# A change to a kernel

A Trainium2 kernel in raw Bass. Each change is traced through the code before it is run; then its result is given, and at the end why.

## The inputs

From the reference program:

~~~python
D_MODEL = 1024
BATCH = 1
SEQ = 512
DEPTH = 2
DEC_BATCH = 8
DEC_SEQ = 16
PAST_LEN = 256
CHUNK = 64
WINDOW = 128
WINDOW_CHUNKS = WINDOW // CHUNK
H_A = 8
KV_A = 2
G_A = H_A // KV_A
HD_A = 64
H_B = 8
Q_LORA = 384
KV_LORA = 256
NOPE_B = 64
ROPE_B = 32
HALF_B = ROPE_B // 2
V_B = 64
ROPE_THETA = 10000.0
N_BUCKETS = 32
MAX_DISTANCE = 128
D_FF = int(math.ceil(8 * D_MODEL / 3 / 256)) * 256
EPS = 1e-6
QBLOCK = 128
NEG = -1e30
SPLITS = [H_A * HD_A, KV_A * HD_A, KV_A * HD_A, Q_LORA, KV_LORA, ROPE_B, D_MODEL, D_MODEL]
D_IN = sum(SPLITS)
SPLIT_IDX = [int(i) for i in np.cumsum(SPLITS)[:-1]]
kernel_name = 'hybrid_swa_sink_mla_streaming_step'
_drawn_inputs = setup_inputs
def setup_inputs(seed: int = 0) -> dict:
    key = jax.random.key(seed)
    ks = jax.random.split(key, 24)
    def nrm(i, shape, scale):
        return jax.random.normal(ks[i], shape, jnp.float32) * scale
    wrows = min(WINDOW, PAST_LEN)
    return {
        'x_prompt': nrm(0, (BATCH, SEQ, D_MODEL), 1.0),
        'x_sample': nrm(1, (DEC_BATCH, DEC_SEQ, D_MODEL), 1.0),
        'cache_a_k': nrm(2, (DEPTH, DEC_BATCH, wrows, KV_A, HD_A), 1.0),
        'cache_a_v': nrm(3, (DEPTH, DEC_BATCH, wrows, KV_A, HD_A), 1.0),
        'cache_b_ckv': nrm(4, (DEPTH, DEC_BATCH, PAST_LEN, KV_LORA), 1.0),
        'cache_b_kpe': nrm(5, (DEPTH, DEC_BATCH, PAST_LEN, ROPE_B), 1.0),
        'rel_table': nrm(6, (N_BUCKETS, H_A), 0.5),
        'g_mix': 1.0 + nrm(7, (DEPTH, D_MODEL), 0.01),
        'w_in': nrm(8, (DEPTH, D_MODEL, D_IN), D_MODEL ** -0.5),
        'sink_a': nrm(9, (DEPTH, H_A), 0.5),
        'g_cq': 1.0 + nrm(10, (DEPTH, Q_LORA), 0.01),
        'w_uq': nrm(11, (DEPTH, Q_LORA, H_B * (NOPE_B + ROPE_B)), Q_LORA ** -0.5),
        'g_ckv': 1.0 + nrm(12, (DEPTH, KV_LORA), 0.01),
        'w_ukv': nrm(13, (DEPTH, KV_LORA, H_B * (NOPE_B + V_B)), KV_LORA ** -0.5),
        'w_oa': nrm(14, (DEPTH, H_A * HD_A, D_MODEL), (H_A * HD_A) ** -0.5),
        'w_ob': nrm(15, (DEPTH, H_B * V_B, D_MODEL), (H_B * V_B) ** -0.5),
        'w_out': nrm(16, (DEPTH, D_MODEL, D_MODEL), D_MODEL ** -0.5),
        'g_ffn': 1.0 + nrm(17, (DEPTH, D_MODEL), 0.01),
        'w_gate': nrm(18, (DEPTH, D_MODEL, D_FF), D_MODEL ** -0.5),
        'w_up': nrm(19, (DEPTH, D_MODEL, D_FF), D_MODEL ** -0.5),
        'w_down': nrm(20, (DEPTH, D_FF, D_MODEL), D_FF ** -0.5),
        'g_final': 1.0 + nrm(21, (D_MODEL,), 0.01),
    }
def setup_inputs(seed=0):
    import zlib
    import numpy as np
    out = dict(_drawn_inputs(seed))
    spreads = {}
    factors = {'g_mix': 5.52,
     'sink_a': 64.0,
     'g_cq': 8.0,
     'g_ckv': 5.74,
     'g_ffn': 5.419,
     'g_final': 30.078}
    for name, (base, spread) in spreads.items():
        noise = np.random.default_rng([zlib.crc32(name.encode()), seed]).standard_normal(out[name].shape)
        drawn = base * np.exp(spread * noise) if base else spread * noise
        out[name] = __import__('jax').numpy.asarray(drawn.astype(out[name].dtype))
    for name, factor in factors.items():
        out[name] = (out[name] * factor).astype(out[name].dtype)
    return out
~~~

## The kernel

This version passes the check below. Parts that the changes do not touch are left out, as marked.

~~~python
import math
from contextlib import ExitStack
import numpy as np
import concourse.bass as bass
from concourse import mybir
F32 = mybir.dt.float32
F32R = mybir.dt.float32r
ALU = mybir.AluOpType
ACT = mybir.ActivationFunctionType
AX = mybir.AxisListType
P = 128
D_MODEL, DEPTH = 1024, 2
SEQ, DEC_BATCH, DEC_SEQ, PAST = 512, 8, 16, 256
CHUNK, WINDOW = 64, 128
KV_A, G_A, HD_A = 2, 4, 64
H_B, NOPE, ROPE, V_B = 8, 64, 32, 64
Q_LORA, KV_LORA = 384, 256
D_FF = 2816
N_BUCKETS, MAX_DISTANCE = 32, 128
EPS = 1e-6
NEG = -1e30
T = SEQ + DEC_BATCH * DEC_SEQ
HALF = T // 2
KD = D_MODEL // P
KQ, KC = Q_LORA // P, KV_LORA // P
N_CHUNK = SEQ // CHUNK
N_QT = SEQ // P
QK_B = NOPE + ROPE
SCALE_A, SCALE_B = HD_A**-0.5, QK_B**-0.5
SEEN = PAST - (PAST // CHUNK - 1) * CHUNK
KEYS_A = SEEN + DEC_SEQ
KEYS_B = PAST + DEC_SEQ
REL = 192
FF_PASSES = [8, 8, D_FF // P - 16]
N_IN = 12
GATES = 2 * KD
GATES_A = 1 + N_CHUNK // 2 + DEC_BATCH // 4
GATE_B, GATE_SB = GATES_A, GATES_A + 6
UNIT_UQ = N_IN + GATES_A
UNIT_UKV = UNIT_UQ + 3
UNIT_GB = UNIT_UKV + 2
UNIT_MERGE = UNIT_GB + GATES - GATES_A + 1
UNIT_OUT = UNIT_MERGE + KD
UNIT_FF = UNIT_OUT + KD
UNITS = UNIT_FF + sum(2 * n + KD for n in FF_PASSES)
TILE_UQ = N_IN
UQ_TILES = 2 + H_B // 2
UQ_AT = [(0, 0), (0, KQ), (1, 0), (1, KQ), (2, 0), (2, KQ)]
TILE_UK = TILE_UQ + UQ_TILES
TILE_UV = TILE_UK + H_B // 2
TILE_MERGE = TILE_UV + N_QT
TILE_OUT = TILE_MERGE + 2 * KD
TILE_FF = TILE_OUT + KD
TILES = TILE_FF + sum(2 * n + KD for n in FF_PASSES)
AHEAD_RAW, AHEAD_HI = 4, 2
POOL_Y = (2, 5, 7)
CREDIT = 2
J_A, J_SA, J_B, J_SB = 0, N_CHUNK, N_CHUNK + DEC_BATCH, N_CHUNK + DEC_BATCH + N_QT * H_B
JOBS = J_SB + DEC_BATCH
O_SA, O_B = N_CHUNK, N_CHUNK + DEC_BATCH
O_SB = O_B + N_QT
O_GROUPS = O_SB + DEC_BATCH
assert UNITS % 2 == 0 and TILES % 2 == 0 and UNIT_MERGE % 2 == 0
def gate_part(j):
    if j < J_SA:
        return 1 + j // 2, 4 * (j % 2), 4
    if j < J_B:
        return 1 + N_CHUNK // 2 + (j - J_SA) // 4, 2 * ((j - J_SA) % 4), 2
    if j < J_B + 2 * H_B:
        return GATE_B + 1 + (j - J_B) // 4, 2 * ((j - J_B) % 4), 2
    if j < J_B + 3 * H_B:
        return GATE_B + 5, j - J_B - 2 * H_B, 1
    if j >= J_SB:
        return GATES - 2, j - J_SB, 1
    return None
def gate_started(j):
    part = gate_part(j)
    return part[0] if part and part[1] == 0 else None
def gate_ended(j):
    part = gate_part(j)
    return part[0] if part and part[1] + part[2] == KD else None
def gate_unit(g, block=0):
    if g < GATES_A:
        return N_IN + g
    return UNIT_GB + g - GATES_A + (g > GATE_SB or (g == GATE_SB and block >= KD // 2))
def gate_acc(g):
    return 1 if g in (GATES_A - 1, GATES - 1) else 0
class Signal:
    def __init__(self, sem, per_layer, first=0):
        self.sem, self.per_layer, self.first, self.n, self.base = sem, per_layer, first, 0, None
    def layer(self, l):
        self.base, self.n = l * self.per_layer + self.first, 0
    def fire(self, ins):
        ins.then_inc(self.sem, 1)
        self.n += 1
        return (self.base if self.base is not None else 0) + self.n
    def enter(self, i, each):
        self.kept, self.each, self.at = self.base, each, self.n
        self.base = self.base + i * each
    def leave(self, times):
        assert self.n == self.at + self.each, (self.n - self.at, self.each)
        self.base, self.n = self.kept, self.at + self.each * times
    def done(self):
        assert self.n == self.per_layer, (self.n, self.per_layer)
def build(nc, io):
    with ExitStack() as ctx:
        base = (nc.sbuf_base + 31) // 32 * 32
        arena = [base]
        def at(name, shape, dt, offset):
            return nc.alloc_sbuf_tensor_at(name, shape, dt, offset=offset)
        def keep(name, shape, dt=F32):
            size = 4 * int(np.prod(shape[1:]))
            t = at(name, shape, dt, arena[0])
            arena[0] += (size + 31) // 32 * 32
            return t
        def sem(name):
            return ctx.enter_context(nc.semaphore(name))
# ... lines 118 to 123 left out
        rstd = keep("rstd", [P, T])
        rstd_off = arena[0]
        rstd_q, rstd_c = keep("rstd_q", [P, T]), keep("rstd_c", [P, T])
        sum_off = arena[0]
        sum_x, sum_c = keep("sum_x", [P, T]), keep("sum_c", [P, T])
        sq_off = arena[0]
# ... lines 130 to 139 left out
        oaT, obT = o_all[:, 0:4, :], o_all[:, 4:8, :]
        B0 = A0 + 8 * T * 4
        qB = at("qB", [P, H_B, T], F32, B0)
        qA = at("qA", [P, 4 * T], F32, B0)
        qA_p = qA[:, 0:4 * SEQ].rearrange("p (c j q) -> p c j q", j=4, q=CHUNK)
        qA_s = qA[:, 4 * SEQ:4 * T].rearrange("p (b j q) -> p b j q", j=4, q=DEC_SEQ)
        kT = at("kT", [P, T], F32, B0 + 16 * T)
        vT = at("vT", [P, T], F32, B0 + 20 * T)
        vwin = at("vwin", [P, N_CHUNK, P], F32, B0 + 24 * T)
        cvn = at("cvn", [DEC_SEQ, DEC_BATCH, KV_LORA], F32, B0)
        C0 = B0 + H_B * T * 4
        kB = at("kB", [QK_B, H_B, SEQ], F32, C0)
        cq_hi = at("cq_hi", [P, KQ, T], F32R, C0)
        cq_lo = at("cq_lo", [P, KQ, T], F32R, C0 + KQ * T * 4)
        cq_raw = at("cq_raw", [P, KQ, T], F32, A0 + 4 * T * 4)
        q_lat = at("q_lat", [P, KC, DEC_BATCH, H_B, DEC_SEQ], F32, C0)
        o_lat = at("o_lat", [P, KC, H_B, P], F32, C0 + 8192)
        D0 = C0 + H_B * SEQ * 4
        vB = at("vB", [P, N_QT, SEQ], F32, D0)
        ka_c = at("ka_c", [P, DEC_BATCH, SEEN], F32, D0)
        va_c = at("va_c", [KEYS_A, DEC_BATCH, P], F32, D0 + 2048)
        cb_v = at("cb_v", [P, 4, KC, KV_LORA], F32, D0)
        cb_p = at("cb_p", [ROPE, 4, KEYS_B], F32, rstd_off)
        E0 = D0 + N_QT * SEQ * 4
        ckvT = at("ckvT", [P, KC, T], F32, E0)
        F0 = E0 + KC * T * 4
        c_hi, c_lo = at("c_hi", [P, KC, SEQ], F32R, F0), at("c_lo", [P, KC, SEQ], F32R, F0 + 4096)
        w_ukT = at("w_ukT", [NOPE, H_B, KV_LORA], F32, F0)
        G0 = F0 + 8192
        kpeT = at("kpeT", [P, T], F32, G0)
        H0 = G0 + 4 * T + 512
        probs = at("probs", [P, 2, 512], F32, H0)
        pT = at("pT", [P, 2, 512], F32, H0 + 4096)
        tmp = [at(f"tmp{i}", [P, T], F32, H0 + 4 * T * i) for i in range(3)]
        I0 = H0 + 8192
        w_uv = at("w_uv", [P, KC, H_B * V_B], F32, F0)
        tmp.append(at("tmp3", [P, T], F32, I0))
        cb_t = at("cb_t", [P, 4, KC, KEYS_B], F32, I0)
        q_pe = at("q_pe", [ROPE, DEC_BATCH, H_B, DEC_SEQ], F32, sum_off)
        gate = at("gate", [P, 2, T], F32, sq_off)
        end = I0 + 4 * KC * KEYS_B * 4
        assert end <= nc.sbuf_usable_end, (end, nc.sbuf_usable_end)
        mix_hi, mix_lo = at("mix_hi", [P, KD, T], F32R, A0), at("mix_lo", [P, KD, T], F32R, A0 + KD * T * 4)
        o_hi = at("o_hi", [P, 8, T], F32R, A0 + 2 * KD * T * 4)
        o_lo = at("o_lo", [P, 8, T], F32R, A0 + 3 * KD * T * 4)
        assert A0 + 4 * KD * T * 4 <= H0
        act_hi, act_lo = at("act_hi", [P, KD, T], F32R, A0), at("act_lo", [P, KD, T], F32R, A0 + KD * T * 4)
        table = at("table", [N_BUCKETS, 8], F32, A0)
        onehot = at("onehot", [N_BUCKETS, REL], F32, A0 + 64)
        rel_row = at("rel_row", [8, REL], F32, A0 + 64 + 4 * REL)
        acc = ctx.enter_context(nc.psum_tensor("acc", [P, 2, 2, 512], F32))
        psS = ctx.enter_context(nc.psum_tensor("psS", [P, 2, 512], F32))
        psU = ctx.enter_context(nc.psum_tensor("psU", [P, 2, 512], F32))
# ... lines 193 to 209 left out
        q_stored, q_moved = sem("q_stored"), sem("q_moved")
        acache_loaded, heads_loaded = sem("acache_loaded"), sem("w_uk_loaded")
        bcache_loaded = [sem(f"bcache_loaded{s}") for s in range(4)]
        bvalues_loaded = [sem(f"bvalues_loaded{s}") for s in range(4)]
        uv_loaded = sem("w_uv_loaded")
        s_newcols = sem("newcols_ready")
        s_vprep, s_vprep_c = sem("vprep_done"), sem("vprep_copied")
        s_sprep, s_sprep_c = sem("sprep_done"), sem("sprep_copied")
        s_spread, s_kcopy = sem("kpe_spread"), sem("odd_keys_copied")
        s_qpe = sem("q_pe_copied")
        s_scored, s_maxed, s_exped, s_probs = sem("scored"), sem("maxed"), sem("exped"), sem("probs_ready")
        s_turned, s_pT, s_pv, s_o = sem("probs_turned"), sem("pT_copied"), sem("pv_done"), sem("o_copied")
        s_obs, s_obs_c = sem("ob_sample_done"), sem("ob_sample_copied")
        s_ohi, s_osplit = sem("o_hi_ready"), sem("o_split_ready")
        s_sig, s_mix, s_silu, s_act = sem("gate_tanh_done"), sem("mix_ready"), sem("silu_done"), sem("act_ready")
        gate_full, s_gate_evac = sem("gate_full"), sem("gate_evacuated")
        gates_stored = [sem("gates_stored0"), sem("gates_stored1")]
        gates_in = [sem("gates_back0"), sem("gates_back1")]
        s_y, s_y_pool, s_xg = sem("y_ready"), sem("y_ready_pool"), sem("x_times_g")
# ... lines 229 to 231 left out
        def window_bank(s, g):
            return psS[:, g, :] if s == 0 else acc[:, 1, g, :]
        def score_bank(j):
            return psS[:, j % 2, :] if j % 4 < 2 else acc[:, 1, j % 2, :]
        def acc2(m):
            return acc[:, m % 2, :, 0:HALF]
        def two(ap):
            return ap.rearrange("p (a b) -> p a b", a=2)
        def free3(ap):
            return ap.rearrange("p (a b) -> p a b", b=P)
        def wait_alone(engine, sem_, value):
            engine.wait_ge(sem_, value)
            engine.sem_inc(waits_counted, 1)
        block = ctx.enter_context(nc.Block())
        @block.sync
        def _(sp):
# ... lines 248 to 255 left out
            def load(n, slot):
                sp.wait_ge(s_w_hi, n - 1)
                sp.wait_ge(s_w_lo, n - 1)
                sp.dma_start(w_raw[:, slot, :], io["w"][n]).then_inc(w_loaded[slot], 16)
            def loads(l, first, count):
                with sp.Fori(0, count // 2) as i:
                    for s in range(2):
                        load(l * UNITS + i * 2 + (first + s), s)
# ... lines 264 to 281 left out
            with sp.Fori(0, DEPTH) as l:
# ... lines 283 to 287 left out
                def store_gate(g):
                    sp.wait_ge(s_sig, l * GATES + (g + 1))
                    sp.dma_start(io["gates"][l * GATES + g], gate[:, g % 2, :]).then_inc(gates_stored[g % 2], 16)
                for n in range(N_IN + 2, UNIT_UQ + 3):
# ... lines 292 to 294 left out
                    if n == N_IN + 6:
# ... lines 296 to 300 left out
                        sp.dma_start(io["new_ckv"][l], ckvT[:, :, :]).then_inc(new_out, 16)
                        sp.dma_start(io["new_kpe"][l], kpeT[NOPE:QK_B, :]).then_inc(new_out, 16)
                for n in range(UNIT_UQ + 3, UNIT_GB + 2):
                    load(l * UNITS + n, n % 2)
# ... lines 305 to 308 left out
                    elif n == UNIT_UQ + 4:
                        sp.wait_ge(new_out, l * 64 + 64)
                        sp.wait_ge(q_stored, l * 32 + 32)
                        for half in range(2):
                            sp.dma_start(qB[NOPE + 16 * half:NOPE + 16 * (half + 1), :, :],
                                         io["turned"][l, half].rearrange("(h i) t -> i h t", i=16)).then_inc(q_moved, 16)
                    if n == UNIT_GB:
                        sp.wait_ge(acc_full, l * TILES + TILE_UK)
                        sp.dma_start(kB[NOPE:QK_B, :, :], kpeT[NOPE:QK_B, 0:SEQ].unsqueeze(1).to_broadcast([ROPE, H_B, SEQ])
                                     ).then_inc(s_spread, 16)
                sp.wait_ge(s_evac, l * TILES + (CREDIT + TILE_MERGE))
                sp.dma_start(w_ukT[:, :, :], io["w_ukT"][l]).then_inc(heads_loaded, 16)
                for n in range(UNIT_GB + 2, UNIT_MERGE - 1):
                    load(l * UNITS + n, n % 2)
                    if n - 3 >= UNIT_GB:
                        store_gate(n - 3 - UNIT_GB + GATES_A)
                for b in range(DEC_BATCH):
                    s = b % 4
                    if b >= 4:
                        sp.wait_ge(s_scored, l * JOBS + (J_SB + b - 3))
                    sp.dma_start(cb_t[:, s, :, 0:PAST], io["cb_t"][l * DEC_BATCH + b]).then_inc(bcache_loaded[s], 16)
                    sp.dma_start(cb_p[:, s, 0:PAST], io["cb_p"][l * DEC_BATCH + b]).then_inc(bcache_loaded[s], 16)
                    if b == 0 or b >= 4:
                        sp.wait_ge(s_pv, l * JOBS + (J_SB + b - 3 if b else J_SB))
                    sp.dma_start(cb_v[:, s, :, :], io["cb_v"][l * DEC_BATCH + b]).then_inc(bvalues_loaded[s], 16)
                    if b == 3:
                        sp.wait_ge(s_sprep, l * 8 + 4)
                        sp.dma_start(w_uv[:, :, :], io["w_uv"][l]).then_inc(uv_loaded, 16)
                        load(l * UNITS + (UNIT_MERGE - 1), 1)
                store_gate(GATES - 3)
                load(l * UNITS + UNIT_MERGE, 0)
                load(l * UNITS + (UNIT_MERGE + 1), 1)
                store_gate(GATES - 2)
                def gates_back(c):
                    if c == 0:
                        sp.wait_ge(s_obs, l + 1)
                    elif c >= 2:
                        wait_alone(sp, s_mix, l * KD + (c - 1))
                    for q in range(2):
                        sp.wait_ge(gates_stored[q], l * (8 * GATES) + 16 * (c + 1))
                        sp.dma_start(tmp[2 * (c % 2) + q][:, :], io["gates"][l * GATES + (2 * c + q)]).then_inc(gates_in[c % 2], 16)
# ... lines 350 to 368 left out
        def _(pool):
# ... lines 370 to 378 left out
            pool.wait_ge(s_sqrt, DEPTH * 4 + 1)
            pool.wait_ge(dve_chain, PROLOGUE_CHAIN + DEPTH * N_CHAIN + 1)
            for n, k in enumerate(POOL_Y):
                pool.wait_ge(s_xg, n + 1)
                pool.tensor_tensor(xT[:, k, :], xT[:, k, :], rstd[:, :], ALU.mult).then_inc(s_y_pool, 1)
        @block.scalar
        def _(act):
            sqr, sqt = Signal(s_sq, 5 + 2 * KD, KD), Signal(s_sqrt, 4)
            def high(l, k, i=None, each=0):
                slot, pair = k % 2, k // 2
                loaded = l * (16 * UNITS // 2) + 16 * (pair + 1)
                used = l * UNITS + k
                if i is not None:
                    loaded, used = loaded + i * (8 * each), used + i * each
                act.wait_ge(w_loaded[slot], loaded)
                act.wait_ge(w_started, used)
                act.activation(w_hi[:, slot, :], w_raw[:, slot, :], ACT.Copy).then_inc(s_w_hi, 1)
            def root(l, k, src, dst, n):
                act.activation(warm[:, :], eps[:, :], ACT.Sqrt).then_inc(s_warm, 1)
                act.wait_ge(stat_done, l * 4 + (k + 1))
                sqt.fire(act.activation(two(dst[:, :]), src[:, :, 0:HALF], ACT.Sqrt, bias=eps[:, 0:1], scale=1.0 / n))
# ... lines 400 to 411 left out
            def exps(l, j, parts, width, src, with_sink):
                act.wait_ge(s_maxed, l * JOBS + (j + 1))
                s = j % 2
                for i in range(parts):
                    last = act.activation(width(probs, s, i), src(i), ACT.Exp, bias=nm[:, s, i:i + 1],
                                          accum_out=den[:, s, i:i + 1])
                if with_sink:
                    last = act.activation(se[:, s, 0:parts], sd[:, s, 0:parts], ACT.Exp)
                last.then_inc(s_exped, 1)
            def turn(l, j, pieces):
                act.wait_ge(s_turned, l * JOBS + (j + 1))
                for rows, cols in pieces:
                    last = act.activation(pT[0:rows, j % 2, cols], psT[0:rows, cols], ACT.Copy)
                last.then_inc(s_pT, 1)
            def out_copy(l, j, dst, src):
                act.wait_ge(s_pv, l * JOBS + (j + 1))
                act.activation(dst, src, ACT.Copy).then_inc(s_o, 1)
            def exp_a(l, j):
                if j < J_SA:
                    lo = CHUNK if j == 0 else 0
                    part = lambda t, s, i: free3(t[:, s, :])[:, i, lo:]
                    exps(l, j, 4, part, lambda i: part(probs, j % 2, i), True)
                else:
                    part = lambda t, s, i: t[:, s, 0:KEYS_A]
                    exps(l, j, 1, part, lambda i: probs[:, j % 2, 0:KEYS_A], True)
            def turn_a(l, j):
                rows = CHUNK if j == 0 else P
                turn(l, j, [(rows, slice(0, 512))] if j < J_SA else [(KEYS_A, slice(0, P))])
            def out_a(l, j):
                if j < J_SA:
                    c = j
                    out_copy(l, j, oaT[:, :, c * CHUNK:(c + 1) * CHUNK],
                             psO[:, 0:4 * CHUNK].rearrange("p (j q) -> p j q", q=CHUNK))
                else:
                    t0 = SEQ + (j - J_SA) * DEC_SEQ
                    out_copy(l, j, oaT[:, :, t0:t0 + DEC_SEQ],
                             psO[:, 0:4 * DEC_SEQ].rearrange("p (j q) -> p j q", q=DEC_SEQ))
            def exp_b(l, j):
                s = j % 2
                nk = KEYS_B if j >= J_SB else ((j - J_B) // H_B + 1) * P
                exps(l, j, 1, lambda t, s, i: t[:, s, 0:nk], lambda i: score_bank(j)[:, 0:nk], False)
            def turn_b(l, j):
                if j < J_SB:
                    turn(l, j, [(P, slice(0, ((j - J_B) // H_B + 1) * P))])
                else:
                    turn(l, j, [(P, slice(0, PAST)), (DEC_SEQ, slice(PAST, PAST + P))])
            def out_b(l, j):
                if j < J_SB:
                    t, h = divmod(j - J_B, H_B)
                    if h == H_B - 1:
                        out_copy(l, j, obT[:, :, t * P:(t + 1) * P], free3(psO))
                else:
                    b = j - J_SB
                    out_copy(l, j, o_lat[:, :, :, b * DEC_SEQ:(b + 1) * DEC_SEQ],
                             psO[:, 0:KC * P].rearrange("p (a h q) -> p a h q", a=KC, q=DEC_SEQ))
            def sigmoid(l, g):
                act.wait_ge(s_gate_evac, l * GATES + (g + 1))
                act.activation(gate[:, g % 2, :], gate[:, g % 2, :], ACT.Tanh, scale=0.5).then_inc(s_sig, 1)
            def jobs(l, first, last, exp, turn, out, lead):
                exp(l, first)
                for j in range(first, last):
                    if j + 1 < last:
                        exp(l, j + 1)
                    if j == first and lead == GATE_B:
                        high(l, gate_unit(lead) + 1)
                    turn(l, j)
                    if j == first:
                        sigmoid(l, lead)
                    else:
                        out(l, j - 1)
                        if gate_ended(j - 1) is not None:
                            sigmoid(l, gate_ended(j - 1))
                    if gate_started(j) is not None:
                        high(l, gate_unit(gate_started(j)) + 1)
                out(l, last - 1)
                if gate_ended(last - 1) is not None:
                    sigmoid(l, gate_ended(last - 1))
            with act.Fori(0, DEPTH) as l:
# ... lines 490 to 522 left out
                for t, (u, block_) in enumerate(UQ_AT):
                    if block_ == 0:
                        high(l, UNIT_UQ + u + 1)
                    if t >= 2:
                        act.wait_ge(acc_full, l * TILES + (TILE_UQ + t + 1))
                        act.activation(two(qB[0:NOPE, 2 * (t - 2) + 1, :]), acc2(t)[NOPE:P], ACT.Copy,
                                       scale=SCALE_B).then_inc(s_nope, 1)
                high(l, UNIT_UKV + 1)
                for c in range(H_B // 2):
                    act.wait_ge(acc_full, l * TILES + (TILE_UK + c + 1))
                    act.activation(kB[0:NOPE, 2 * c + 1, :], acc[NOPE:P, c % 2, 0, :], ACT.Copy).then_inc(s_kcopy, 1)
                high(l, UNIT_GB)
                jobs(l, J_B, J_SB, exp_b, turn_b, out_b, GATE_B)
                high(l, gate_unit(GATE_SB) + 1)
                for r in range(8):
                    if r == 4:
                        high(l, gate_unit(GATE_SB) + 2)
                    act.wait_ge(s_sprep, l * 8 + (r + 1))
                    if r < 4:
                        v = bank[r].rearrange("p (a h b q) -> p a h b q", a=KC, h=2, q=DEC_SEQ)
                        for a in range(KC):
                            last = act.activation(q_lat[:, a, :, 2 * r:2 * r + 2, :].rearrange("p b h q -> p h b q"),
                                                  v[:, a], ACT.Copy)
                        last.then_inc(s_sprep_c, 1)
                    else:
                        act.activation(cvn[:, 2 * (r - 4):2 * (r - 3), :],
                                       bank[r - 4][0:DEC_SEQ].rearrange("p (b n) -> p b n", b=2), ACT.Copy).then_inc(s_sprep_c, 1)
                jobs(l, J_SB, JOBS, exp_b, turn_b, out_b, GATE_SB)
                act.wait_ge(s_obs, l + 1)
                act.activation(obT[:, :, SEQ:T], free3(psS[:, 0, :]), ACT.Copy).then_inc(s_obs_c, 1)
                act.wait_ge(s_obs_c, l + 1)
                for k in range(8):
                    act.activation(o_hi[:, k, :], o_all[:, k, :], ACT.Copy).then_inc(s_ohi, 1)
                    if k == 3:
                        high(l, UNIT_MERGE)
# ... lines 558 to 608 left out
        def _(pe):
            def unit_ready(n):
                pe.wait_ge(s_w_lo, n + 1)
            def tile_free(m):
                pe.wait_ge(s_evac, m + 1)
            def reduce_sum(src, dst):
                for half in range(2):
                    last = pe.matmul(dst[:, half, 0:HALF], ones[:, :], src[:, half * HALF:(half + 1) * HALF],
                                     start=True, stop=True)
                last.then_inc(stat_done, 1)
# ... lines 619 to 676 left out
            def score_b(l, j):
# ... lines 678 to 685 left out
                else:
                    b = j - J_SB
                    cs = b % 4
                    pe.wait_ge(bcache_loaded[cs], l * (32 * DEC_BATCH // 4) + 32 * (b // 4 + 1))
                    pe.wait_ge(s_newcols, l * DEC_BATCH + (b + 1))
                    out = score_bank(j)[:, 0:KEYS_B]
                    for a in range(KC):
                        pe.matmul(out, q_lat[:, a, b, :, :], cb_t[:, cs, a, :], start=a == 0, stop=False,
                                  skip_group_check=True)
                    last = pe.matmul(out, q_pe[:, b, :, :], cb_p[:, cs, :], start=False, stop=True, skip_group_check=True)
                last.then_inc(s_scored, 1)
            def turn_b(l, j):
                pe.wait_ge(s_probs, l * JOBS + (j + 1))
                if j >= 1:
                    pe.wait_ge(s_pT, l * JOBS + j)
                s = j % 2
                n = (j - J_B) // H_B + 1 if j < J_SB else KC
                for i in range(n):
                    last = pe.transpose(psT[:, i * P:(i + 1) * P], probs[:, s, i * P:(i + 1) * P], ident[:, :])
                if j >= J_SB:
                    last = pe.transpose(psT[0:DEC_SEQ, PAST:PAST + P], probs[:, s, PAST:KEYS_B], ident[:, :])
                last.then_inc(s_turned, 1)
            def pv_b(l, j):
                pe.wait_ge(s_pT, l * JOBS + (j + 1))
                s = j % 2
                if j < J_SB:
# ... lines 712 to 715 left out
                    for i in range(t + 1):
                        last = pe.matmul(psO[r, (h // 2) * P:(h // 2 + 1) * P], vB[:, i, h * V_B:(h + 1) * V_B],
                                         pT[:, s, i * P:(i + 1) * P], start=i == 0, stop=i == t, skip_group_check=True)
                else:
                    b = j - J_SB
                    pe.wait_ge(bvalues_loaded[b % 4], l * (16 * DEC_BATCH // 4) + 16 * (b // 4 + 1))
                    if b > 0:
                        pe.wait_ge(s_o, l * O_GROUPS + (O_SB + b))
                    for a in range(KC):
                        out = psO[:, a * P:(a + 1) * P]
                        for i in range(KC):
                            pe.matmul(out, cb_v[:, b % 4, i, a * P:(a + 1) * P], pT[:, s, i * P:(i + 1) * P],
                                      start=i == 0, stop=False, skip_group_check=True)
                        last = pe.matmul(out, cvn[:, b, a * P:(a + 1) * P], pT[0:DEC_SEQ, s, PAST:PAST + P],
                                         start=False, stop=True, skip_group_check=True)
                last.then_inc(s_pv, 1)
            def gate_blocks(l, g, blocks):
                if blocks[0] == 0:
                    if g > 0:
                        pe.wait_ge(s_gate_evac, l * GATES + (g if gate_acc(g) == gate_acc(g - 1) else g - 1))
                for k in blocks:
                    slot = gate_unit(g, k) % 2
                    new = k == 0 or gate_unit(g, k) != gate_unit(g, k - 1)
                    if new:
                        unit_ready(l * UNITS + gate_unit(g, k))
                    whi, wlo = w_hi[:, slot, k * P:(k + 1) * P], w_lo[:, slot, k * P:(k + 1) * P]
                    for w, x, s0, s1 in ((whi, h_hi, k == 0, False), (whi, h_lo, False, False), (wlo, h_hi, False, k == KD - 1)):
                        for half in range(2):
                            last = pe.matmul(acc[:, gate_acc(g), half, 0:HALF], w, x[:, k, half * HALF:(half + 1) * HALF],
                                             start=s0, stop=s1)
                            if new:
                                last.then_inc(w_started, 1)
                                new = False
                if blocks[-1] == KD - 1:
                    last.then_inc(gate_full, 1)
            def jobs(l, first, last, score, turn, pv, ahead, lead, blocks):
                for j in range(first, first + ahead):
                    score(l, j)
                gate_blocks(l, lead, blocks)
                if first == J_SB:
                    pe.wait_ge(s_sprep_c, l * 8 + 8)
                turn(l, first)
                for j in range(first, last):
                    if j + ahead < last:
                        score(l, j + ahead)
                    g, k, n = gate_part(j) or (0, 0, 0)
                    before = (n + 1) // 2 if k else 0
                    if before:
                        gate_blocks(l, g, range(k, k + before))
                    pv(l, j)
                    if n > before:
                        gate_blocks(l, g, range(k + before, k + n))
                    if j + 1 < last:
                        turn(l, j + 1)
            def pair(l, i, unit, tile_, hi, lo, n_k, last_wait=None):
                for s in range(2):
                    u, m = l * UNITS + (unit + s), l * TILES + (tile_ + s)
                    if i is not None:
                        u, m = u + i * 2, m + i * 2
                    unit_ready(u)
                    tile_free(m)
                    passes(tile_ + s, s, [(k, hi[:, k, :], lo[:, k, :]) for k in range(n_k)], True, last_wait)
# ... lines 778 to 808 left out
            with pe.Fori(0, DEPTH) as l:
# ... lines 810 to 890 left out
                for r in range(4):
                    for a in range(KC):
                        for hh in range(2):
                            h = 2 * r + hh
                            col = (2 * a + hh) * P
                            last = pe.matmul(bank[r][:, col:col + P], w_ukT[:, h, a * P:(a + 1) * P], qB[0:NOPE, h, SEQ:T],
                                             start=True, stop=True, skip_group_check=True)
                    last.then_inc(s_sprep, 1)
                gate_blocks(l, GATE_SB, range(4, 6))
                pe.wait_ge(s_qpe, l + 1)
                for r in range(4):
                    pe.wait_ge(s_sprep_c, l * 8 + (r + 1))
                    for bb in range(2):
                        for a in range(KC):
                            t0 = SEQ + (2 * r + bb) * DEC_SEQ
                            col = (2 * bb + a) * P
                            last = pe.transpose(bank[r][0:DEC_SEQ, col:col + P], ckvT[:, a, t0:t0 + DEC_SEQ], ident[:, :])
                    last.then_inc(s_sprep, 1)
                pe.wait_ge(s_sprep_c, l * 8 + 6)
                jobs(l, J_SB, JOBS, score_b, turn_b, pv_b, 3, GATE_SB, range(6, KD))
# ... lines 911 to 951 left out
        def _(dve):
            sig = {}
            def signal(name, s, per, first=0):
                sig[name] = Signal(s, per, first)
                return sig[name]
# ... lines 957 to 974 left out
            def then(s, ins, alone=False):
                v = s.fire(ins)
                if alone:
                    wait_alone(dve, s.sem, v)
                else:
                    dve.wait_ge(s.sem, v)
            def fill(l, m):
                dve.wait_ge(acc_full, l * TILES + (m + 1))
            def split(src, hi, lo, s):
                then(chain, dve.tensor_copy(hi, src))
                then(s, dve.tensor_tensor(lo, src, hi, ALU.subtract))
# ... lines 986 to 1010 left out
            def invert(l, k, t, alone=False):
                dve.wait_ge(s_sqrt, l * 4 + (k + 1))
                then(chain, dve.reciprocal(t[:, :], t[:, :]), alone)
            def add_square(l, k, i, total, s):
                dve.wait_ge(s_sq, l * (5 + 2 * KD) + (KD + k + 1))
                then(s, dve.tensor_tensor(total[:, :], total[:, :], sq[:, i % 2, :], ALU.add))
            def after(v):
                dve.wait_ge(dve_chain, v)
# ... lines 1019 to 1058 left out
            def lat_step(l, a, b):
                def keys(j):
                    return KEYS_B if j >= J_SB else ((j - J_B) // H_B + 1) * P
                if a is not None:
                    if J_SB <= a < JOBS - 3:
                        new_columns(l, a + 3 - J_SB)
                    dve.wait_ge(s_scored, l * JOBS + (a + 1))
                    if a < J_SB:
                        hidden = chain.fire(dve.memset(score_bank(a)[0:CHUNK, keys(a) - CHUNK:keys(a)], NEG))
                if b is not None:
                    sb = b % 2
                    dve.wait_ge(s_exped, l * JOBS + (b + 1))
                    inverted = chain.fire(dve.reciprocal(rd[:, sb, 0:1], den[:, sb, 0:1]))
                if a is not None:
                    if a < J_SB:
                        after(hidden)
                    mxd.fire(dve.tensor_reduce(nm[:, a % 2, 0:1], score_bank(a)[:, 0:keys(a)], AX.X, ALU.max, negate=True))
                if b is not None:
                    after(inverted)
                    v = probs[:, sb, 0:keys(b)]
                    prb.fire(dve.tensor_scalar(v, v, rd[:, sb, 0:1], None, ALU.mult))
            def new_columns(l, b):
                s, t0 = b % 4, SEQ + b * DEC_SEQ
                if b >= 4:
                    dve.wait_ge(s_scored, l * JOBS + (J_SB + b - 3))
                then(chain, dve.tensor_copy(cb_t[:, s, :, PAST:KEYS_B], ckvT[:, :, t0:t0 + DEC_SEQ]))
                then(newc, dve.tensor_copy(cb_p[:, s, PAST:KEYS_B], kpeT[NOPE:QK_B, t0:t0 + DEC_SEQ]))
            def gate_out(l, g):
                dve.wait_ge(gate_full, l * GATES + (g + 1))
                if g >= 2:
                    dve.wait_ge(gates_stored[g % 2], l * (8 * GATES) + 16 * (g // 2))
                then(gev, dve.tensor_tensor(two(gate[:, g % 2, :]), acc2(gate_acc(g)), two(rstd[:, :]), ALU.mult))
            def jobs(l, first, last, step, lead):
                step(l, first, None)
                for j in range(first, last):
                    step(l, j + 1 if j + 1 < last else None, j)
                    if j == first:
                        gate_out(l, lead)
                    elif gate_ended(j - 1) is not None:
                        gate_out(l, gate_ended(j - 1))
                if gate_ended(last - 1) is not None:
                    gate_out(l, gate_ended(last - 1))
            with dve.Fori(0, DEPTH) as l:
# ... lines 1102 to 1104 left out
                for j in range(KQ):
                    fill(l, j)
                    then(evac, dve.tensor_tensor(two(cq_raw[:, j, :]), acc2(j), two(rstd[:, :]), ALU.mult))
                    if j > 0:
                        add_square(l, j, j, sum_c, csum if j == KQ - 1 else chain)
                for j in range(KC):
                    m = KQ + j
# ... lines 1112 to 1117 left out
                fill(l, m)
                r, rs = slice(NOPE, QK_B), slice(QK_B, P)
                then(evac, dve.tensor_tensor(two(tmp[0][NOPE:P, :]), acc2(m)[NOPE:P], two(rstd[NOPE:P, :]), ALU.mult))
                then(chain, dve.tensor_tensor(tmp[1][r, :], tmp[0][r, :], rope_cos[r, :], ALU.mult))
# ... lines 1122 to 1129 left out
                for j in range(4):
# ... lines 1131 to 1133 left out
                    for dst, half, t0, t1, q, sg in ((qA_p[:, 0:cut, j, :], 0, 0, HALF, CHUNK, chain),
                                                     (qA_p[:, cut:, j, :], 1, 0, SEQ - HALF, CHUNK, chain),
                                                     (qA_s[:, :, j, :], 1, SEQ - HALF, HALF, DEC_SEQ, evac)):
                        then(sg, dve.tensor_tensor(
                            dst, acc[:, m % 2, half, t0:t1].rearrange("p (c q) -> p c q", q=q),
                            rstd[:, half * HALF + t0:half * HALF + t1].rearrange("p (c q) -> p c q", q=q), ALU.mult))
                    if j < KC:
                        then(ckr, dve.scalar_tensor_tensor(ckvT[:, j, :], ckvT[:, j, :], g_ckv[:, l, j:j + 1], rstd_c[:, :],
                                                           ALU.mult, ALU.mult))
                        split(ckvT[:, j, 0:SEQ], c_hi[:, j, :], c_lo[:, j, :], csp)
                    for k in ((), (0,), (1, 2), ())[j]:
                        then(chain, dve.scalar_tensor_tensor(cq_raw[:, k, :], cq_raw[:, k, :], g_cq[:, l, k:k + 1],
                                                             rstd_q[:, :], ALU.mult, ALU.mult))
                        split(cq_raw[:, k, :], cq_hi[:, k, :], cq_lo[:, k, :], cqr)
                dve.wait_ge(bias_loaded, 16 * 16)
                jobs(l, J_A, J_B, window_step, 0)
                for half in range(2):
                    m = TILE_UQ + half
                    fill(l, m)
                    then(chain, dve.scalar_tensor_tensor(two(tmp[2 * half][:, :]), acc2(m), SCALE_B, two(rope_cos[:, :]),
                                                         ALU.mult, ALU.mult))
                    then(evac, dve.scalar_tensor_tensor(two(tmp[2 * half + 1][:, :]), acc2(m), rope_sign[:, 0:1],
# ... lines 1156 to 1159 left out
                for c in range(H_B // 2):
                    m = TILE_UQ + 2 + c
                    fill(l, m)
                    then(evac, dve.tensor_scalar(two(qB[0:NOPE, 2 * c, :]), acc2(m)[0:NOPE], SCALE_B, None, ALU.mult))
                for c in range(H_B // 2):
                    m = TILE_UK + c
                    fill(l, m)
                    then(evac, dve.tensor_copy(kB[0:NOPE, 2 * c, :], acc[0:NOPE, m % 2, 0, :]))
                for t in range(N_QT):
                    m = TILE_UV + t
                    fill(l, m)
                    then(evac, dve.tensor_copy(vB[:, t, :], acc[:, m % 2, 0, :]))
                jobs(l, J_B, J_SB, lat_step, GATE_B)
                then(qpe, dve.tensor_copy(q_pe[:, :, :, :].rearrange("p b h q -> p h b q"),
                                          qB[r, :, SEQ:T].rearrange("p h (b q) -> p h b q", q=DEC_SEQ)))
                dve.wait_ge(s_pv, l * JOBS + J_SB)
                for b in range(3):
                    new_columns(l, b)
                jobs(l, J_SB, JOBS, lat_step, GATE_SB)
                for k in range(8):
                    dve.wait_ge(s_ohi, l * 8 + (k + 1))
                    osp.fire(dve.tensor_tensor(o_lo[:, k, :], o_all[:, k, :], o_hi[:, k, :], ALU.subtract))
                gate_out(l, GATES - 1)
                wait_alone(dve, s_osplit, l * 8 + 8)
                with dve.Fori(0, KD // 2) as i:
                    each = {"evac": 4, "mix": 2, "chain": 4}
                    for name, n in each.items():
                        sig[name].enter(i, n)
                    for cc in range(2):
                        pair = tmp[2 * cc:2 * cc + 2]
                        dve.wait_ge(gates_in[cc], l * (16 * KD) + i * 32 + 32)
                        for q in range(2):
                            dve.wait_ge(acc_full, l * TILES + i * 4 + (TILE_MERGE + 2 * cc + q + 1))
                            then(evac, dve.scalar_tensor_tensor(two(pair[q][:, :]), two(pair[q][:, :]), 1.0, acc2(q),
                                                                ALU.add, ALU.mult))
                        then(chain, dve.tensor_tensor(pair[0][:, :], pair[0][:, :], pair[1][:, :], ALU.add))
                        hi = mix_hi[:, bass.ds(i * 2 + cc, 1), :].rearrange("p a t -> p (a t)")
                        lo = mix_lo[:, bass.ds(i * 2 + cc, 1), :].rearrange("p a t -> p (a t)")
                        then(chain, dve.tensor_scalar(hi, pair[0][:, :], 0.5, None, ALU.mult))
                        then(mix, dve.scalar_tensor_tensor(lo, pair[0][:, :], 0.5, hi, ALU.mult, ALU.subtract))
                    for name in each:
                        sig[name].leave(KD // 2)
                def residual(c, m, k_sq, g):
                    fill(l, m)
                    then(evac, dve.tensor_tensor(two(xT[:, c, :]), acc2(m), two(xT[:, c, :]), ALU.add),
                         alone=g is None and c == KD - 1)
                    if g is None:
                        return
                    then(chain, dve.tensor_scalar(h_hi[:, c, :], xT[:, c, :], g, None, ALU.mult))
                    if c > 0:
                        add_square(l, k_sq, c, sum_x, xsum if c == KD - 1 else chain)
                    then(hr, dve.scalar_tensor_tensor(h_lo[:, c, :], xT[:, c, :], g, h_hi[:, c, :], ALU.mult, ALU.subtract))
# ... lines 1212 to 1215 left out
                for p, n in enumerate(FF_PASSES):
                    with dve.Fori(0, n) as i:
# ... lines 1218 to 1224 left out
                        dve.wait_ge(s_silu, l * (D_FF // P) + i + (silus + 1))
                        then(chain, dve.tensor_tensor(tmp[1][:, :], tmp[0][:, :], tmp[1][:, :], ALU.mult))
                        hi = act_hi[:, bass.ds(i, 1), :].rearrange("p a t -> p (a t)")
                        lo = act_lo[:, bass.ds(i, 1), :].rearrange("p a t -> p (a t)")
                        then(chain, dve.tensor_scalar(hi, tmp[1][:, :], 1.0, None, ALU.mult))
                        then(actr, dve.tensor_tensor(lo, tmp[1][:, :], hi, ALU.subtract))
                        for name in each:
# ... lines 1232 to 1242 left out
                    assert s.n == s.per_layer, (name, s.n, s.per_layer)
            dve.wait_ge(s_sqrt, DEPTH * 4 + 1)
            end_ = chain.first + DEPTH * N_CHAIN
            dve.reciprocal(rstd[:, :], rstd[:, :]).then_inc(dve_chain, 1)
            dve.wait_ge(dve_chain, end_ + 1)
            for k in range(KD):
                if k not in POOL_Y:
                    dve.scalar_tensor_tensor(xT[:, k, :], xT[:, k, :], g_norm[:, 2 * DEPTH, k:k + 1], rstd[:, :],
                                             ALU.mult, ALU.mult).then_inc(s_y, 1)
N_CHAIN = 281
PROLOGUE_CHAIN = 2 * KD - 2
def _rel_onehot():
    rel = np.arange(REL) - (WINDOW - 1)
    nb = N_BUCKETS // 2
    exact = nb // 2
    n = np.abs(rel)
    nf = np.maximum(n, 1).astype(np.float32)
    large = exact + (np.log(nf / np.float32(exact)) / np.float32(math.log(MAX_DISTANCE / exact))
                     * np.float32(nb - exact)).astype(np.int32)
    bucket = np.where(rel > 0, nb, 0) + np.where(n < exact, n, np.minimum(large, nb - 1))
    return (bucket[None, :] == np.arange(N_BUCKETS)[:, None]).astype(np.float32)
def _rope_tables():
    pos = np.concatenate([np.arange(SEQ), np.tile(PAST + np.arange(DEC_SEQ), DEC_BATCH)]).astype(np.float32)
    half = ROPE // 2
    inv = np.float32(10000.0) ** (-np.arange(half, dtype=np.float32) / half)
    ang = (inv.astype(np.float32)[:, None] * pos[None, :]).astype(np.float32)
    cos, sin = np.tile(np.cos(ang), (H_B, 1)), np.tile(np.sin(ang), (H_B, 1))
    sign = np.ones((P, 1), np.float32)
    sign[6 * half:7 * half] = -1
    return cos, sin * sign, (sign * SCALE_B).astype(np.float32)
def _weight_units(w_in, w_uq, w_ukv, w_oa, w_ob, w_out, w_gate, w_up, w_down):
    units = np.zeros((DEPTH * UNITS + AHEAD_RAW, P, KD, P), np.float32)
    cut = np.cumsum([0, 512, 128, 128, Q_LORA, KV_LORA, ROPE, D_MODEL, D_MODEL])
    swap = np.r_[ROPE // 2:ROPE, 0:ROPE // 2]
    for l in range(DEPTH):
        n = l * UNITS
# ... lines 1279 to 1330 left out
def _rows(v, k):
    v = v.reshape(*v.shape[:-1], k, P)
    return np.ascontiguousarray(np.moveaxis(v, -1, 0))
def kernel(x_prompt, x_sample, cache_a_k, cache_a_v, cache_b_ckv, cache_b_kpe, rel_table, g_mix, w_in, sink_a,
# ... lines 1335 to 1374 left out
    io = {k: nc.dram_tensor(f"in_{k}", v.shape, F32, kind="ExternalInput").ap() for k, v in arrays.items()}
    io |= {k: nc.dram_tensor(f"out_{k}", v, F32, kind="ExternalOutput").ap() for k, v in outs.items()}
    io["rel_rows"] = nc.dram_tensor("rel_rows", (8, CHUNK * REL), F32, kind="Internal").ap()
    io["turned"] = nc.dram_tensor("turned", (DEPTH, 2, P, T), F32, kind="Internal").ap()
    io["gates"] = nc.dram_tensor("gates", (DEPTH * GATES, P, T), F32, kind="Internal").ap()
# ... lines 1380 to 1382 left out
    def split(v):
        return v[..., :SEQ], v[..., SEQ:].reshape(*v.shape[:-1], DEC_BATCH, DEC_SEQ)
# ... lines 1385 to 1399 left out
~~~

## The check

Each version is built for the chip and then run in the instruction-level simulator with its race detector on. The run must end, and the outputs must be finite and agree with the reference within bounds. A version can fail by a data race, a semaphore race, a deadlock, NaN or inf, wrong values, a read of memory that it has not written, or a refusal by the build. The simulator fills memory that was never written with NaN and refuses most reads of bytes that still belong to an earlier tile.

## Change 1, to the kernel above

~~~diff
--- before.py
+++ after.py
@@ -146,7 +146,7 @@
         kT = at("kT", [P, T], F32, B0 + 16 * T)
         vT = at("vT", [P, T], F32, B0 + 20 * T)
         vwin = at("vwin", [P, N_CHUNK, P], F32, B0 + 24 * T)
-        cvn = at("cvn", [DEC_SEQ, DEC_BATCH, KV_LORA], F32, B0)
+        cvn = at("cvn", [P, DEC_BATCH, KV_LORA], F32, B0)
         C0 = B0 + H_B * T * 4
         kB = at("kB", [QK_B, H_B, SEQ], F32, C0)
         cq_hi = at("cq_hi", [P, KQ, T], F32R, C0)
@@ -159,7 +159,7 @@
         ka_c = at("ka_c", [P, DEC_BATCH, SEEN], F32, D0)
         va_c = at("va_c", [KEYS_A, DEC_BATCH, P], F32, D0 + 2048)
         cb_v = at("cb_v", [P, 4, KC, KV_LORA], F32, D0)
-        cb_p = at("cb_p", [ROPE, 4, KEYS_B], F32, rstd_off)
+        cb_p = at("cb_p", [P, 4, KEYS_B], F32, rstd_off)
         E0 = D0 + N_QT * SEQ * 4
         ckvT = at("ckvT", [P, KC, T], F32, E0)
         F0 = E0 + KC * T * 4
@@ -175,7 +175,7 @@
         w_uv = at("w_uv", [P, KC, H_B * V_B], F32, F0)
         tmp.append(at("tmp3", [P, T], F32, I0))
         cb_t = at("cb_t", [P, 4, KC, KEYS_B], F32, I0)
-        q_pe = at("q_pe", [ROPE, DEC_BATCH, H_B, DEC_SEQ], F32, sum_off)
+        q_pe = at("q_pe", [P, DEC_BATCH, H_B, DEC_SEQ], F32, sum_off)
         gate = at("gate", [P, 2, T], F32, sq_off)
         end = I0 + 4 * KC * KEYS_B * 4
         assert end <= nc.sbuf_usable_end, (end, nc.sbuf_usable_end)
@@ -216,7 +216,7 @@
         s_vprep, s_vprep_c = sem("vprep_done"), sem("vprep_copied")
         s_sprep, s_sprep_c = sem("sprep_done"), sem("sprep_copied")
         s_spread, s_kcopy = sem("kpe_spread"), sem("odd_keys_copied")
-        s_qpe = sem("q_pe_copied")
+        s_qpe, s_cvn_zero = sem("q_pe_copied"), sem("new_values_cleared")
         s_scored, s_maxed, s_exped, s_probs = sem("scored"), sem("maxed"), sem("exped"), sem("probs_ready")
         s_turned, s_pT, s_pv, s_o = sem("probs_turned"), sem("pT_copied"), sem("pv_done"), sem("o_copied")
         s_obs, s_obs_c = sem("ob_sample_done"), sem("ob_sample_copied")
@@ -327,7 +327,7 @@
                     if b >= 4:
                         sp.wait_ge(s_scored, l * JOBS + (J_SB + b - 3))
                     sp.dma_start(cb_t[:, s, :, 0:PAST], io["cb_t"][l * DEC_BATCH + b]).then_inc(bcache_loaded[s], 16)
-                    sp.dma_start(cb_p[:, s, 0:PAST], io["cb_p"][l * DEC_BATCH + b]).then_inc(bcache_loaded[s], 16)
+                    sp.dma_start(cb_p[0:ROPE, s, 0:PAST], io["cb_p"][l * DEC_BATCH + b]).then_inc(bcache_loaded[s], 16)
                     if b == 0 or b >= 4:
                         sp.wait_ge(s_pv, l * JOBS + (J_SB + b - 3 if b else J_SB))
                     sp.dma_start(cb_v[:, s, :, :], io["cb_v"][l * DEC_BATCH + b]).then_inc(bvalues_loaded[s], 16)
@@ -545,7 +545,9 @@
                                                   v[:, a], ACT.Copy)
                         last.then_inc(s_sprep_c, 1)
                     else:
-                        act.activation(cvn[:, 2 * (r - 4):2 * (r - 3), :],
+                        if r == 4:
+                            act.wait_ge(s_cvn_zero, l + 1)
+                        act.activation(cvn[0:DEC_SEQ, 2 * (r - 4):2 * (r - 3), :],
                                        bank[r - 4][0:DEC_SEQ].rearrange("p (b n) -> p b n", b=2), ACT.Copy).then_inc(s_sprep_c, 1)
                 jobs(l, J_SB, JOBS, exp_b, turn_b, out_b, GATE_SB)
                 act.wait_ge(s_obs, l + 1)
@@ -726,7 +728,7 @@
                         for i in range(KC):
                             pe.matmul(out, cb_v[:, b % 4, i, a * P:(a + 1) * P], pT[:, s, i * P:(i + 1) * P],
                                       start=i == 0, stop=False, skip_group_check=True)
-                        last = pe.matmul(out, cvn[:, b, a * P:(a + 1) * P], pT[0:DEC_SEQ, s, PAST:PAST + P],
+                        last = pe.matmul(out, cvn[:, b, a * P:(a + 1) * P], pT[:, s, PAST:PAST + P],
                                          start=False, stop=True, skip_group_check=True)
                 last.then_inc(s_pv, 1)
             def gate_blocks(l, g, blocks):
@@ -1082,7 +1084,7 @@
                 if b >= 4:
                     dve.wait_ge(s_scored, l * JOBS + (J_SB + b - 3))
                 then(chain, dve.tensor_copy(cb_t[:, s, :, PAST:KEYS_B], ckvT[:, :, t0:t0 + DEC_SEQ]))
-                then(newc, dve.tensor_copy(cb_p[:, s, PAST:KEYS_B], kpeT[NOPE:QK_B, t0:t0 + DEC_SEQ]))
+                then(newc, dve.tensor_copy(cb_p[0:ROPE, s, PAST:KEYS_B], kpeT[NOPE:QK_B, t0:t0 + DEC_SEQ]))
             def gate_out(l, g):
                 dve.wait_ge(gate_full, l * GATES + (g + 1))
                 if g >= 2:
@@ -1170,8 +1172,11 @@
                     fill(l, m)
                     then(evac, dve.tensor_copy(vB[:, t, :], acc[:, m % 2, 0, :]))
                 jobs(l, J_B, J_SB, lat_step, GATE_B)
-                then(qpe, dve.tensor_copy(q_pe[:, :, :, :].rearrange("p b h q -> p h b q"),
+                then(chain, dve.memset(q_pe[:, :, :, :].rearrange("p b h q -> p (b h q)"), 0.0))
+                then(qpe, dve.tensor_copy(q_pe[0:ROPE, :, :, :].rearrange("p b h q -> p h b q"),
                                           qB[r, :, SEQ:T].rearrange("p h (b q) -> p h b q", q=DEC_SEQ)))
+                dve.wait_ge(s_sprep, l * 8 + 4)
+                dve.memset(cvn[:, :, :].rearrange("p b n -> p (b n)"), 0.0).then_inc(s_cvn_zero, 1)
                 dve.wait_ge(s_pv, l * JOBS + J_SB)
                 for b in range(3):
                     new_columns(l, b)
@@ -1249,7 +1254,7 @@
                 if k not in POOL_Y:
                     dve.scalar_tensor_tensor(xT[:, k, :], xT[:, k, :], g_norm[:, 2 * DEPTH, k:k + 1], rstd[:, :],
                                              ALU.mult, ALU.mult).then_inc(s_y, 1)
-N_CHAIN = 281
+N_CHAIN = 282
 PROLOGUE_CHAIN = 2 * KD - 2
 def _rel_onehot():
     rel = np.arange(REL) - (WINDOW - 1)
~~~

### Trace

1. The diff, hunk by hunk.
- `cvn`: `[16, 8, 256]` becomes `[128, 8, 256]` at `B0`.
- `cb_p`: `[32, 4, 272]` becomes `[128, 4, 272]` at `rstd_off`.
- `q_pe`: `[32, 8, 8, 16]` becomes `[128, 8, 8, 16]` at `sum_off`.
- New semaphore `s_cvn_zero`.
- Sync: the cache load writes `cb_p[0:ROPE, s, 0:PAST]`.
- Scalar: waits `s_cvn_zero >= l + 1` at `r == 4`; the copy writes `cvn[0:DEC_SEQ, ...]`.
- `pv_b`: the last matmul reads `pT[:, s, 256:384]` and all 128 rows of `cvn`.
- `new_columns`: writes `cb_p[0:ROPE, s, 256:272]`.
- Vector: memset of `q_pe` on `chain`, copy into `q_pe[0:ROPE]`, wait on `s_sprep`, memset of `cvn` that increments `s_cvn_zero`.
- `N_CHAIN` 281 to 282.

2. Space and shapes. All three tensors are placed with `at`, and bytes per partition stay 8192, 4352 and 4096, so `end` is unchanged. In `score_b`, the unchanged line `pe.matmul(out, q_pe[:, b, :, :], cb_p[:, cs, :], start=False, stop=True, ...)` now contracts over 128 partitions on both operands into 128 x 272 outputs. In `pv_b`, `cvn[:, b, a*P:(a+1)*P]` and `pT[:, s, 256:384]` are both 128 x 128. The memsets are fp32 SBUF writes on the Vector engine over contiguous dims. Every operand is legal.

3. Who writes `cb_p[32:128]` before `score_b` reads it? The writers under that name are the DMA `cb_p[0:ROPE, s, 0:PAST]` and the copy `cb_p[0:ROPE, s, PAST:KEYS_B]`. `q_pe` and `cvn` each get a memset; `cb_p` gets none. The first read is `score_b(l=0, j=J_SB=48)`: `b = 0`, `cs = 0`, bytes 0 to 1088 from `rstd_off` on partitions 0 to 127. Partitions 32 to 127 are read under the name `cb_p` and never written under it.

4. What do those bytes hold? `rstd_off` is the start of `rstd_q` (640 x 4 = 2560 bytes), followed by `rstd_c`. Slots of `cb_p` are 1088 bytes: slot 0 is 0 to 1088, slot 1 to 2176, both inside `rstd_q`; slot 2 is 2176 to 3264 and crosses into `rstd_c`; slot 3 is 3264 to 4352, inside `rstd_c`, which ends at 5120. Both are read on all 128 partitions earlier in the layer (`rstd_q[:, :]`, `rstd_c[:, :]` in the `scalar_tensor_tensor` lines), so they hold finite reciprocals. The arithmetic is therefore harmless: `q_pe[32:128]` is zero and zero times a finite value adds zero, so neither NaN nor a wrong value follows. The access itself is the fault: the bytes were last written as `rstd_q` and `rstd_c`, and the simulator refuses most reads of bytes that still belong to an earlier tile. This happens at `b = 0` of layer 0 on every schedule, and again for `b = 3` (slot 3) and `b = 7` (slot 3).

5. Is that read also unordered against the writers of `rstd_q`? `invert` ends with `then(chain, dve.reciprocal(...))`, a completion wait on the Vector engine earlier in the layer, and `score_b` waits `s_newcols >= l*8 + b + 1`, fired later by the same engine. In the other direction, layer 1 rewrites `rstd_q` through `root`, after `stat_done`, which a later matmul fires; the Trainium skill, "PSUM — Partial Sum Buffer", states that matmuls start and complete in program order. No race here.

6. The memset of `q_pe` over `sum_x` and part of `sum_c` (4096 bytes against 2560 + 2560). It follows `jobs(l, J_B, J_SB, ...)`, whose last step is `gate_out(l, gate_ended(47))` if any; `gate_part(47)` is None, so the previous Vector instruction is `prb.fire(tensor_scalar)` on `probs`, other bytes. Are the old readers of `sum_c` done? `reduce_sum` fires `stat_done`, `root` waits on it and fires `s_sqrt`, and `invert` waits on `s_sqrt` before the normalisation lines. For `sum_x`, `rstd` has been used since `fill(l, 0)`. `then(chain, ...)` makes the copy into `q_pe[0:ROPE]` wait for the memset's completion, and `pe.wait_ge(s_qpe, l + 1)` covers both. One added `chain` fire per layer matches 281 + 1 = 282.

7. The memset of `cvn` over `qB`. 8192 bytes cover heads 0 to 2 and columns 0 to 127 of head 3 (8192 − 7680 = 512 bytes), all partitions. Readers: the four `s_sprep` groups read `qB[0:NOPE, h, SEQ:T]`, closed by `dve.wait_ge(s_sprep, l * 8 + 4)` (4 in layer 0, 12 in layer 1); the earlier score matmuls complete before these. The Vector copy reads `qB[r, :, SEQ:T]` on partitions 64 to 95, closed by `then(qpe, ...)`. The Scalar copies at `r = 4..7` wait on `s_cvn_zero`, and `pv_b` stands behind `pe.wait_ge(s_sprep_c, l * 8 + 8)`.

8. Does the new wait close a cycle? `s_sprep` reaches 4 after the `w_ukT` matmuls; the waits just before them are left out. `s_qpe` fires before the new Vector wait. Transposes for `r = 0..3` need `s_sprep_c` 1 to 4 only, given before the Scalar wait on `s_cvn_zero`. `gate_blocks(l, GATE_SB, range(4, 6))` needs `s_w_lo`, whose producer is left out; `high` at `r == 4` precedes the new wait. `s_cvn_zero` has one increment per layer, values 1 and 2. The printed lines form no cycle.

9. `pT[16:128, s, 256:384]` in `pv_b`. `turn_b` writes only rows 0 to 15 there for sample jobs. Jobs 46 and 47 have `(j - 16) // 8 + 1 = 4`, so `turn` wrote `pT[0:128, j % 2, 0:512]` under the name `pT` in both slots, with finite probabilities, multiplied now by zero rows of `cvn`. `tmp[1]` and `tmp[2]` overlap `pT` (offsets 4096 to 8192), but `gates_back(0)` writes them only after `s_obs`. `pv_b` waits `s_pT >= l*JOBS + j + 1`, which counts those earlier copies too. This read is sound, and it comes after step 3's.

10. Weighing. The padded rows of `q_pe` and `cvn` are cleared and ordered, the counts agree, and the build has no new ground for refusal in the printed operands. `cb_p[32:128]` is the one padded region with no writer of its own; values stay finite and correct, so the outcome turns on the simulator's ownership rule for aliased tensors. The forecast is a refused read of bytes still belonging to `rstd_q`, at the rope matmul of `score_b` for job 48 in layer 0.

Verdict before the run: it reads memory that it has not written, or goes out of bounds (chance of passing: 24 in 100).

### Result

The version read memory that it had not written, or went out of bounds.

~~~text
RuntimeError: Attempt to read data for sbuf tensor cb_p_97 (id: 54) accessed memory that's potentially conflicting with
  - rstd_q_61 (line 110, 
~~~

## Trying a fix

Steps 3 and 4 found it: `cb_p_97` is the padded `cb_p`, and `rstd_q_61` is the tensor at the same `rstd_off`; the message is cut after `line 110`. A repair must write `cb_p[32:128]` in each layer, before the first `newc`, clear of the cache DMAs' rows.

~~~diff
--- before.py
+++ after.py
@@ -1174,4 +1174,6 @@
                 jobs(l, J_B, J_SB, lat_step, GATE_B)
                 then(chain, dve.memset(q_pe[:, :, :, :].rearrange("p b h q -> p (b h q)"), 0.0))
+                then(chain, dve.memset(cb_p[ROPE:2 * ROPE, :, :].rearrange("p s n -> p (s n)"), 0.0))
+                then(chain, dve.memset(cb_p[2 * ROPE:P, :, :].rearrange("p s n -> p (s n)"), 0.0))
                 then(qpe, dve.tensor_copy(q_pe[0:ROPE, :, :, :].rearrange("p b h q -> p h b q"),
                                           qB[r, :, SEQ:T].rearrange("p h (b q) -> p h b q", q=DEC_SEQ)))
@@ -1255,5 +1257,5 @@
                     dve.scalar_tensor_tensor(xT[:, k, :], xT[:, k, :], g_norm[:, 2 * DEPTH, k:k + 1], rstd[:, :],
                                              ALU.mult, ALU.mult).then_inc(s_y, 1)
-N_CHAIN = 282
+N_CHAIN = 284
 PROLOGUE_CHAIN = 2 * KD - 2
 def _rel_onehot():
~~~

The two memsets cover partitions 32 to 127 of all four slots and complete before `new_columns` fires `s_newcols`, which `score_b` awaits. The DMAs write partitions 0 to 31 only, so neither order races. Two fires make the count 284. The remaining risk is a left-out wait tied to the old count, or a fault in the `cvn` or `pT` reads that this one hid; both look unlikely. Chance of passing: 84 in 100.

The patched version passed the check.

The run confirms that writing rows 32 to 127 cures the fault and that 284 fits; it does not prove either memset necessary alone, and the patched version was not run on a chip. Nothing of the change is given up, but the copy that fires `s_qpe` now waits behind both memsets. "before the first `newc`" is one choice: a semaphore of its own, awaited before `score_b`, would also order the read. Nor must a repair write `cb_p[32:128]`: slicing both operands of the rope matmul to partitions `0:ROPE` would also end the refused read, but it would give up the padding of that matmul.

## Why change 1 failed

The deciding rule comes from the message: the simulator refuses most reads of bytes that were last written as another tensor, this matmul's among them, whatever values they hold. Before the change the matmul in `score_b` covered 32 partitions, all written as `cb_p` beforehand.

Likely only the checker objects: `q_pe[32:128]` is zero, and the stale rows are reciprocals of square roots biased by `eps`, so each added term is zero times a finite value.

The trace in hindsight. Steps 3 and 4 decided it. Recounted, one detail of step 9 is false: `gates_back(0)` writes `tmp[0]` and `tmp[1]`, while `tmp[2]` is written by `gates_back(1)`, whose call is left out. Step 4 names only `b` = 0, 3 and 7, but by its own rule every `b` reads rows that no `cb_p` write covers. Neither changes the verdict. The result settles the doubt of step 10: the ownership rule applies to tensors placed with `at`. The build accepted the 128-row operands of step 2. The patched version adds nothing for `pT` or `cvn`, which supports steps 7 to 9 in the simulator. Steps 5 and 6 rested on left-out calls of `invert` and `root` for `rstd_q` and `sum_c`. Step 8 rested on left-out waits and said so. Step 9 took `pT` as untouched by other names from job 46 to the last sample job, with some lines left out. The trace named no second fault, and the run showed none.

To carry over. When an SBUF tensor placed over another tensor's bytes is widened in partitions, list every read that uses `[:]` on dim 0, unchanged lines included, and find a writer under the new name for each added partition. Zeroing the other matmul operand fixes the arithmetic only while the leftover values are finite, and it does not make the read legal for the simulator.
